# A change to a kernel

A Trainium2 kernel in raw Bass. Each change is traced through the code before it is run; then its result is given, and at the end why.

## The inputs

From the reference program:

~~~python
D_MODEL = 1024
BATCH = 1
SEQ = 512
DEPTH = 1
CHUNK = 64
D_MIX = D_MODEL
HEAD_DIM = 64
ATT_WIDTH = 3 * D_MIX // 8
ATT_HEADS = ATT_WIDTH // HEAD_DIM
ATT_PAST_CHUNKS = 8
ATT_BAND = (ATT_PAST_CHUNKS + 1) * CHUNK
REL_CLIP = 128
ML_WIDTH = 3 * D_MIX // 8
ML_HEADS = ML_WIDTH // HEAD_DIM
CONV_WIDTH = 4
GLA_WIDTH = D_MIX - ATT_WIDTH - ML_WIDTH
GLA_HEADS = 4
GLA_DV = GLA_WIDTH // GLA_HEADS
GLA_DK = GLA_DV // 2
GLA_KW = GLA_HEADS * GLA_DK
GLA_RANK = 16
GLA_TAU = 16.0
IN_SPLITS = (ATT_WIDTH, ATT_WIDTH, ATT_WIDTH, ATT_WIDTH,
             ML_WIDTH, ML_WIDTH, ML_WIDTH, ML_WIDTH, ML_HEADS, ML_HEADS, ML_WIDTH,
             GLA_KW, GLA_KW, GLA_WIDTH, GLA_RANK, GLA_WIDTH)
D_IN = sum(IN_SPLITS)
EPS = 1e-6
NEG = -1e30
DEPTH_2 = 2
MEM_LEN = 256
N_MIXERS = 3
N_MIX_HEADS = 12
MIX_WIDTH = N_MIX_HEADS * HEAD_DIM
N_MEM_HEADS = 4
MEM_WIDTH = N_MEM_HEADS * HEAD_DIM
OUT_WIDTH = MIX_WIDTH + MEM_WIDTH
Q_BLOCK = 128
MLA_Q_RANK = 256
MLA_KV_RANK = 128
def setup_inputs(seed=0):
    out = dict(first_inputs(seed))
    for name, value in second_inputs(seed + 1).items():
        if name != "x":
            out[name + "_2"] = value
    return out
def setup_inputs(seed=0):
    import zlib
    import numpy as np
    out = dict(_drawn_inputs(seed))
    spreads = {}
    factors = {'b_alpha': 3.353,
     'rel_bias': 8.0,
     'mem_norm_2': 8.0,
     'mem_q_gain_2': 8.0,
     'mem_k_gain_2': 8.0,
     'fox_q_gain_2': 3.997,
     'fox_k_gain_2': 4.813,
     'mla_qa_norm_2': 8.0,
     'mla_kva_norm_2': 5.508,
     'mla_q_gain_2': 8.0,
     'mla_k_gain_2': 8.0,
     'ffn_conv_b_2': 5.606}
    for name, (base, spread) in spreads.items():
        noise = np.random.default_rng([zlib.crc32(name.encode()), seed]).standard_normal(out[name].shape)
        drawn = base * np.exp(spread * noise) if base else spread * noise
        out[name] = jnp.asarray(drawn.astype(out[name].dtype))
    for name, factor in factors.items():
        out[name] = (out[name] * factor).astype(out[name].dtype)
    return out
~~~

## The kernel

This version passes the check below. Parts that the changes do not touch are left out, as marked.

~~~python
import itertools
from contextlib import ExitStack, contextmanager
import numpy as np
import concourse.bass as bass
from concourse import mybir
F32 = mybir.dt.float32
F32R = mybir.dt.float32r
BF16 = mybir.dt.bfloat16
I32 = mybir.dt.int32
ALU = mybir.AluOpType
ACT = mybir.ActivationFunctionType
AX = mybir.AxisListType.X
MUL, ADD, SUB, MAX, MIN = ALU.mult, ALU.add, ALU.subtract, ALU.max, ALU.min
P = 128
# ... lines 15 to 68 left out
OFFSET = {}
_at = 0
for _key, _c in CHUNKS.items():
# ... lines 72 to 81 left out
class Signal:
    def __init__(self, K, sem):
        self.K, self.sem, self.n = K, sem, 0
    def up(self, *names, frees=(), by=1):
        self.n += by
        for name in names:
            assert self.K.counting or self.K.value[name] == (self, self.n), name
            self.K.value[name] = (self, self.n)
        for name in frees:
            self.K.freed.setdefault(name, {})[id(self)] = (self, self.n)
        return self.sem, by
    def last(self):
        return self, self.n
class Waits:
    def __init__(self, e, K):
        self.e, self.K, self.seen = e, K, {}
    def wait_ge(self, signal, value):
        if value > self.seen.get(id(signal), 0):
            self.seen[id(signal)] = value
            self.e.wait_ge(signal.sem, value)
class Ring:
    def __init__(self, K, buffers, place=None):
        self.K, self.buffers, self.place, self.n = K, buffers, {} if place is None else place, 0
        K.rings.append(self)
# ... lines 106 to 111 left out
    def take(self, q, name):
        b = self.buffers[self.n % len(self.buffers)]
        self.n += 1
        self.place[name] = b
        return b.take(q, name)
    def __getitem__(self, name):
        return self.place.get(name, self.buffers[0]).t
class Buffer:
    def __init__(self, K, t, after=()):
        self.K, self.t, self.after, self.holder = K, t, after, None
    def take(self, q, name):
        if self.holder is not None:
            for signal, value in self.K.freed.get(self.holder, {}).values():
                q.wait_ge(signal, value)
            assert self.K.counting or self.holder in self.K.freed, (self.holder, name)
        else:
            for event in self.after:
                q.wait_ge(*self.K.at(event))
        self.holder = name
        return self.t
class Counted:
    def then_inc(self, sem, by):
        return self
class Counting:
    ins = Counted()
    def wait_ge(self, sem, value):
        pass
# ... lines 139 to 144 left out
    def at(self, name):
        if self.counting:
            return self.value.get(name, (self.pe, 0))
        return self.value[name]
    def bank(self, name):
        return self.in_bank.get(name, self.RA.buffers[0]).t
# ... lines 151 to 173 left out
def sp_load(e, q, K):
# ... lines 175 to 178 left out
    src = K.d["wts"][OFFSET[key]:OFFSET[key] + P * w].rearrange("(p w) -> p w", p=P)
    if i >= 3:
        q.wait_ge(*K.at(("wlo", i - 3)))
    e.dma_start(K.stage[i % 3][:, 0:w], src).then_inc(*K.wts_in[i % 3].up(("staged", i), by=16))
# ... lines 183 to 205 left out
        K.nhi, K.hi_at = (i + 1, 0) if last else (i, p.stop)
# ... lines 207 to 214 left out
        K.nlo, K.lo_at = (i + 1, 0) if last else (i, p.stop)
# ... lines 216 to 219 left out
class Parts:
    def __init__(self, gen, hi, lo, base=0):
        self.gen, self.hi, self.lo, self.base = gen, hi, lo, base
def pe_fm(e, q, K, key, x, kt, n, ring=None, rows=P, name=None, mid=None):
    i, hi, lo = K.chunk(q, *key)
    o = (ring or K.RA).take(q, name or key)[0:rows, 0:n]
    for k in range(kt):
        q.wait_ge(*K.at((x.gen, "hi", k)))
        q.wait_ge(*K.at((x.gen, "lo", k)))
# ... lines 229 to 232 left out
def pe_tm(e, q, K, key, g, x, tiles, cols, mid=None):
    outs = []
    i, hi, lo = K.chunk(q, key, g, 0)
    for c in range(tiles):
        outs.append(K.RA.take(q, (key, g, "c", c))[:, 0:cols])
        for k in range(4):
            q.wait_ge(*K.at((x.gen, "hi", k)))
            q.wait_ge(*K.at((x.gen, "lo", k)))
# ... lines 241 to 247 left out
    for c in range(tiles):
        for k in range(4):
            q.wait_ge(*K.at((x.gen, "hi", k + 4)))
            q.wait_ge(*K.at((x.gen, "lo", k + 4)))
# ... lines 252 to 255 left out
def pe_tiles(e, q, K, key, g, x, tiles, cols, extra=None, soon=False):
    two = [K.chunk(q, key, g, half) for half in range(2)]
    def products(c, half):
# ... lines 259 to 262 left out
        for k in range(4 * half, 4 * half + 4):
            q.wait_ge(*K.at((x.gen, "hi", k)))
            q.wait_ge(*K.at((x.gen, "lo", k)))
# ... lines 266 to 279 left out
def pe_turn(e, q, K, name, src, tiles, ring=None):
    b = (ring or K.RA).take(q, name)
    for c in range(tiles):
        z = e.transpose(b[:, c * P:(c + 1) * P], src(c), K.ident[:])
    z.then_inc(*K.pe.up(name))
def act_hi(e, q, K, name, bank, hi, scale=None):
# ... lines 286 to 291 left out
def dve_lo(e, q, K, name, bank, made, lo, hi, scale=None):
# ... lines 293 to 299 left out
def act_rstd(e, q, K, name, o, i, n, frees=()):
    e.activation(o, i, ACT.Ln, scale=1.0 / n, bias=K.epsc[0:i.shape[0], 0:1]).then_inc(*K.act.up((name, "ln"), frees=frees))
    q.wait_ge(*K.at((name, "ln")))
    e.activation(o, o, ACT.Exp, scale=-0.5).then_inc(*K.act.up(name))
def act_token_squares(e, q, K, name, src, tiles, at, loaded):
    for c in range(tiles):
        for hf in range(2):
            t = K.tmp.take(q, (name, "junk", c, hf))
            q.wait_ge(*K.at((loaded, c)))
            e.activation(t[:], src[:, c, hf * 512:(hf + 1) * 512], ACT.Square,
# ... lines 310 to 323 left out
    def mset(name, ap, v, after=None):
# ... lines 325 to 355 left out
def sp_init(e, q, K):
# ... lines 357 to 364 left out
    for hh in range(6):
        src = K.d["rel_ext"][hh:hh + 1, 1:513]
        skew = bass.AP(tensor=src.tensor, offset=src.offset, ap=[[1, P], [1, 512]])
# ... lines 368 to 474 left out
def act_sigmoid_ln(e, q, K, name, t, src, made):
    q.wait_ge(*K.at(made))
    e.activation(t, src, ACT.Exp, scale=-1.0).then_inc(*K.act.up((name, "exp")))
    q.wait_ge(*K.at((name, "exp")))
    e.activation(t, t, ACT.Ln, bias=1.0).then_inc(*K.act.up((name, "ln")))
def act_sigmoid(e, q, K, name, t, src, made):
    act_sigmoid_ln(e, q, K, name, t, src, made)
    q.wait_ge(*K.at((name, "ln")))
    e.activation(t, t, ACT.Exp, scale=-1.0).then_inc(*K.act.up((name, "sig")))
def act_den(e, q, K):
# ... lines 485 to 512 left out
    e.activation(K.gts[0:12, :], b[0:12, :], ACT.Identity, bias=K.bg[:, 0:1]).then_inc(*K.act.up("gts"))
# ... lines 514 to 524 left out
    for c in range(4):
        if c == 0:
            t = K.tmp.take(q, "al")
            q.wait_ge(*K.at("alrow"))
            e.activation(t[:], K.bank("alrow")[:], ACT.Identity, bias=K.col("b_alpha")).then_inc(
# ... lines 530 to 548 left out
    for c in range(4):
# ... lines 550 to 553 left out
        e.activation(K.G[:, c, :], K.G[:, c, :], ACT.Ln, bias=1.0).then_inc(*K.act.up(("mo", "ln", c)))
# ... lines 555 to 588 left out
def dve_den(e, q, K):
# ... lines 590 to 625 left out
    for c in range(4):
# ... lines 627 to 638 left out
        if c == 2:
            q.wait_ge(*K.at("aj"))
            e.tensor_tensor_scan(K.Am, ones6, K.aj[:], 0.0, MUL, MAX).then_inc(*K.dve.up("Am"))
# ... lines 642 to 727 left out
        q.wait_ge(*K.at(("gg", "silu", c)))
        q.wait_ge(*K.pool.last())
        e.tensor_tensor(K.gg[:, c, :], K.gg[:, c, :], K.ggn[:], MUL).then_inc(*K.pool.up(("gg", c)))
        yield
def pool_masks(e, q, K):
    q.wait_ge(*K.at(("att", "fin", 2)))
    q.wait_ge(*K.pool.last())
    for i, b in enumerate(K.kl.buffers + K.ql.buffers):
        q.wait_ge(*K.pool.last())
        e.memset(b.t[:], 0.0).then_inc(*K.pool.up("levels0" if i == 3 else ("levels0", i)))
    q.wait_ge(*K.pool.last())
    e.memset(K.msk[:], 0.0).then_inc(*K.pool.up("msk0"))
    for li in range(2, 7):
        s = 64 >> li
        nb = P // (2 * s)
        v4 = K.msk[:, li - 2, :].rearrange("p (a b s) -> p a b s", a=nb, b=2)[:, :, 1, :]
        q.wait_ge(*K.pool.last())
        e.memset(v4, 1.0).then_inc(*K.pool.up(("msk", li, 0)))
        q.wait_ge(*K.at(("msk", li, 0)))
        e.affine_select(out=v4, in_=v4, pattern=[[-2 * s, nb], [0, s]], compare_op=ALU.is_ge, fill=0.0, base=0,
                        channel_multiplier=1).then_inc(*K.pool.up(("msk", li, 1)))
        q.wait_ge(*K.at(("msk", li, 1)))
        e.affine_select(out=v4, in_=v4, pattern=[[2 * s, nb], [0, s]], compare_op=ALU.is_ge, fill=0.0, base=s - 1,
                        channel_multiplier=-1).then_inc(*K.pool.up(("msk", li)))
        if li > 3:
            pool_decay(e, q, K, DECAYS[li - 4])
        yield
def sp_again(e, q, K):
    x = K.d["x"].rearrange("a (c p) n -> p (a c) n", p=P)
    mem = K.d["mem_2"].rearrange("a (c p) n -> p (a c) n", p=P)
    q.wait_ge(*K.at(("ml", "y", 5)))
    e.dma_start(K.fgr[:], K.d["final_g"].rearrange("(a n) -> a n", a=1).to_broadcast([P, D])).then_inc(
        *K.late_in.up("fgr", by=16))
    yield
    q.wait_ge(*K.at(("gl", "B", LEVELS[-1], 3)))
    for c in range(4):
        e.dma_start(K.xt[:, c, :], x[:, c, :]).then_inc(*K.again_in.up(*["x2_in"] * (c == 3), by=16))
    q.wait_ge(*K.at(("gl", "O", 3)))
    for c in range(2):
        e.dma_start(K.memt[:, c, :], mem[:, c, :]).then_inc(*K.mem_in[c].up(("mem_in", c), by=16))
    yield
class Head:
    def __init__(self, q, k, v, width, ready, v_ready, causal=False, bias=None, prep=None, low=None, add=None,
                 paired=False, tri=None, factor=None):
        self.q, self.k, self.v, self.width, self.ready, self.v_ready = q, k, v, width, ready, v_ready
# ... lines 773 to 779 stand in the diff
        self.out_bank = out_bank
        self.items = []
        for h in range(0, len(heads), 2):
            order = [(i, s) for i in range(4) for s in range(2)] if heads[h].paired else [(i, s) for s in range(2) for i in range(4)]
            self.items += [(h + s, i) for i, s in order]
        if given:
            assert sorted(given) == sorted(self.items)
            self.items = given
        self.first = {h: min(t for t, item in enumerate(self.items) if item[0] == h) for h in range(len(heads))}
        self.begin = {min(self.first[h], self.first[h + 1]): h // 2 for h in range(0, len(heads), 2)}
        self.last = [max(t for t, item in enumerate(self.items) if item[0] // 2 == p) for p in range(len(heads) // 2)]
        self.given, self.pta = given, pta
        self.steps = range(-2, len(self.items) + 8)
    def n(self, t):
# ... lines 794 to 802 stand in the diff
                return self.heads[h].prep, "qk"[t - t0 + 4]
        return None
    def done(self, t):
        return self.last.index(t) if t in self.last else None
    def turned_on_act(self, t):
        return self.st is not None or (self.pta is not None and self.items[t][0] < 4)
    def post(self, t):
        return self.done(t - 7) if self.gen else None
# ... lines 811 to 817 stand in the diff
                q.wait_ge(*K.at(r))
            z[t] = e.matmul(b[:, 0:n], H.q(i), H.k(n), start=True, stop=not (H.causal or H.low or H.add or H.tri))
        for t, i, H, n, b in at:
            if H.low:
                e.matmul(b[:, 0:n], H.q(i), H.low(i, n)[1], start=False, stop=False)
        for t, i, H, n, b in at:
            if H.low:
                z[t] = e.matmul(b[:, 0:n], H.low(i, n)[0], H.k(n), start=False, stop=not (H.causal or H.add or H.tri))
        for t, i, H, n, b in at:
            if H.add:
                e.matmul(b[:, 0:n], *H.add(n), start=False, stop=False)
            if H.causal:
                q.wait_ge(*K.at("maskb"))
                z[t] = e.matmul(b[:, n - P:n], K.identb[:], K.maskb[:], start=False, stop=True)
        for part in range(2):
            for t, i, H, n, b in at:
                if H.tri:
                    o = n - P + 64 * part
                    z[t] = e.matmul(b[:, o:o + 64], *H.tri(part), start=False, stop=part == 1)
        for t, i, H, n, b in at:
            z[t].then_inc(*K.pe.up((A.name, "S", t), frees=H.prep(None) if H.prep and i == 3 else ()))
    def turn(t):
        n = A.n(t)
        b = A.T.take(q, (A.name, "T", t))
        q.wait_ge(*K.at((A.name, "P", t)))
        for j in range(n // P):
            z = e.transpose(b[:, j * P:(j + 1) * P], A.P[A.name, "P", t][:, j * P:(j + 1) * P], K.ident[:])
        z.then_inc(*K.pe.up((A.name, "T", t), frees=[(A.name, "P", t)]))
    def pv(t):
        h, i = A.items[t]
        n = A.n(t)
        if t in A.begin:
            A.O.go_on_at(A.out_bank(h // 2))
            A.O.take(q, (A.name, "O", h // 2))
        at = ((h % 2) * 4 + i) * 64
        o = K.bank((A.name, "O", h // 2))[:, at:at + 64]
        q.wait_ge(*K.at((A.name, "pt", t)))
        for j in range(n // P):
            for r in A.heads[h].v_ready(j):
                q.wait_ge(*K.at(r))
            z = e.matmul(o, A.pt[A.name, "pt", t][:, j * P:(j + 1) * P], A.heads[h].v(j), start=j == 0, stop=j == n // P - 1)
        z.then_inc(*K.pe.up((A.name, "pv", t), frees=[(A.name, "pt", t)]))
    for t in A.steps:
        late = 0 <= t < N and A.R is not None and A.items[t][0] >= 4
        if 0 <= t < N and A.scored(t) and not late:
            score(A.scored(t))
        if 3 <= t <= N + 2:
            turn(t - 3)
        if 5 <= t <= N + 4:
            pv(t - 5)
        p = A.post(t)
        if p is not None:
            q.wait_ge(*K.at((A.name, "fin", p)))
            b = A.T.take(q, (A.name, "yT", p))
            for c in range(4):
                z = e.transpose(b[:, c * P:(c + 1) * P], A.y[A.name, "y", p][:, c, :], K.ident[:])
            z.then_inc(*K.pe.up((A.name, "yT", p), frees=[(A.name, "y", p)]))
        if A.prep(t):
            prep, which = A.prep(t)
            name, src, nz = prep(which)
            b = A.R.take(q, (name, "T"))
            for r in nz:
                q.wait_ge(*K.at(r))
            for c in range(4):
                z = e.transpose(b[0:96, c * P:(c + 1) * P], src(c), K.ident[:])
            z.then_inc(*K.pe.up((name, "T")))
        if late:
            score(A.scored(t))
        yield
def act_att(e, q, K, A):
    N = len(A.items)
    def soft(t):
# ... lines 890 to 896 stand in the diff
            m = A.mx[:, h, i:i + 1]
            q.wait_ge(*K.at(made))
            q.wait_ge(*K.at((A.name, "mx0", t)))
            e.activation(m, m, ACT.Identity, scale=factor).then_inc(*K.act.up((A.name, "mx", t)))
# ... lines 901 to 907 stand in the diff
        if 3 <= t <= N + 2 and A.turned_on_act(t - 3):
            n = A.n(t - 3)
            o = (A.pt if A.pta is None else A.pta).take(q, (A.name, "pt", t - 3))
            act_evac(e, q, K, (A.name, "pt", t - 3), (A.name, "T", t - 3), o[:, 0:n], K.bank((A.name, "T", t - 3))[:, 0:n])
        if A.prep(t):
            prep, which = A.prep(t)
            name, scale, r = prep(which + "h")
            hi = K.mring[which].take(q, name)
            for x in r:
                q.wait_ge(*K.at(x))
            q.wait_ge(*K.at((name, "T")))
            e.activation(hi[0][:], K.bank((name, "T"))[0:96, :], ACT.Identity, scale=scale).then_inc(*K.act.up((name, "hi")))
        p = A.post(t)
        if p is not None:
            kt = (p + 6) % 8
            act_hi(e, q, K, (A.gen, "hi", kt), (A.name, "yT", p), K.hhi[:, kt, :])
        yield
def dve_att(e, q, K, A):
    N = len(A.items)
    def soft(t):
        h, i = A.items[t]
        n, m = A.n(t), A.mx[:, h, i:i + 1]
        if A.heads[h].bias:
            s = A.st.take(q, (A.name, "s", t))
            q.wait_ge(*K.at("U"))
            q.wait_ge(*K.at((A.name, "S", t)))
            e.tensor_tensor_reduce(s[:, 0:n], K.bank((A.name, "S", t))[:, 0:n], A.heads[h].bias(n), 1.0, -3e38, ADD, MAX,
                                   m).then_inc(*K.dve.up((A.name, "mx0", t), frees=[(A.name, "S", t)]))
            q.wait_ge(*K.at((A.name, "mx0", t)))
# ... lines 937 to 943 stand in the diff
        rr = A.rs[:, 2 * p:2 * p + 2, :]
        if tiles[0] == 0:
            q.wait_ge(*K.at((A.name, "pv", A.last[p])))
            e.reciprocal(rr, rr).then_inc(*K.dve.up((A.name, "rr", p)))
            if A.y is not None:
                A.y.take(q, (A.name, "y", p))
            q.wait_ge(*K.at((A.name, "rr", p)))
        for i in tiles:
            ov = b[:, :].rearrange("p (h i n) -> p h i n", h=2, i=4)[:, :, i, :]
            e.tensor_tensor(A.out(p, i), ov, rr[:, :, i:i + 1].to_broadcast([P, 2, 64]), MUL).then_inc(
                *K.dve.up((A.name, "fin", p) if i == 3 else (A.name, "fin", p, i), frees=[(A.name, "O", p)] * (i == 3)))
    late = 0 if A.st is not None else 1
    for t in A.steps:
        if late <= t < N + late:
            soft(t - late)
        p = A.post(t - 1)
        if p is not None:
            kt = (p + 6) % 8
            dve_lo(e, q, K, (A.gen, "lo", kt), (A.name, "yT", p), (A.gen, "hi", kt), K.hlo[:, kt, :], K.hhi[:, kt, :])
        if 3 <= t <= N + 2 and not A.turned_on_act(t - 3):
            n = A.n(t - 3)
            o = A.pt.take(q, (A.name, "pt", t - 3))
            dve_evac(e, q, K, (A.name, "pt", t - 3), (A.name, "T", t - 3), o[:, 0:n], K.bank((A.name, "T", t - 3))[:, 0:n])
        if A.prep(t - 1):
            prep, which = A.prep(t - 1)
            name, scale, r = prep(which + "h")
            hi, lo = K.mring[which][name]
            q.wait_ge(*K.at((name, "hi")))
            e.scalar_tensor_tensor(out=lo[:], in0=K.bank((name, "T"))[0:96, :], scalar=scale, in1=hi[:].bitcast(F32),
                                   op0=MUL, op1=SUB).then_inc(*K.dve.up((name, "lo"), frees=[(name, "T")]))
        for wait, tiles in ((6, (2, 3)), (5, (0, 1))):
            if A.done(t - wait) is not None:
                finish(A.done(t - wait), tiles)
        yield
def att_heads(K):
    def head(h):
        hf, m = half(h), h // 2
        def bias(n):
            base = K.U[:, h, n - 1:n]
            return bass.AP(tensor=base.tensor, offset=base.offset, ap=[base.ap[0], [-1, n]])
        return Head(lambda i: K.aqh[hf, m, i * P:(i + 1) * P], lambda n: K.akh[hf, m, 0:n],
                    lambda j: K.av[:, j, h * 64:(h + 1) * 64], lambda i: P * (i + 1),
                    [("aqh", m), ("aql", m), ("akh", m), ("akl", m)], lambda j: [("av", j)], bias=bias,
                    low=lambda i, n: (K.aql[hf, m, i * P:(i + 1) * P], K.akl[hf, m, 0:n]), paired=True)
    return [head(h) for h in range(6)]
def act_log_sigmoid(e, q, K, name, src, rows):
    t = K.tmp.take(q, (name, "ls"))[0:rows, :]
    q.wait_ge(*K.at((name, "pre")))
    e.activation(t, src, ACT.Abs).then_inc(*K.act.up((name, "abs")))
# ... lines 993 to 995 left out
    e.activation(t, t, ACT.Ln, bias=1.0).then_inc(*K.act.up((name, "ln")))
def dve_log_sigmoid(e, q, K, name, src, rows):
    q.wait_ge(*K.at((name, "ln")))
    e.scalar_tensor_tensor(out=src, in0=src, scalar=0.0, in1=K.tmp[name, "ls"][0:rows, :], op0=MIN, op1=SUB).then_inc(
# ... lines 1000 to 1007 left out
def pe_ml(e, q, K):
    for u in range(ML_STEPS):
# ... lines 1010 to 1015 left out
        at = [(h, J, K.RS1.take(q, ("ml", "S", h, J))) for h, J in ml_pair(u)]
        for h, J, b in at:
# ... lines 1018 to 1020 left out
            e.matmul(b[:, 0:n], K.cqk[half(h), 3 + h // 2, J * P:(J + 1) * P], K.cqk[half(h), h // 2, J * P:T],
                     start=True, stop=True).then_inc(*K.pe.up(("ml", "S", h, J)))
# ... lines 1023 to 1037 left out
def act_ml(e, q, K):
    for u in range(ML_STEPS):
        for h, J in ml_pair(u):
# ... lines 1041 to 1045 left out
            e.activation(t[:, 0:n], K.bank(("ml", "A", h))[:, J * P:T], ACT.Exp, scale=-1.0,
                         bias=K.acol[:, J, h:h + 1]).then_inc(
# ... lines 1048 to 1062 left out
def dve_ml(e, q, K):
    for u in range(ML_STEPS):
        for h, J in ml_pair(u):
# ... lines 1066 to 1069 left out
            q.wait_ge(*K.at(("ml", "S", h, J)))
            q.wait_ge(*K.at(("ml", "d", h, J)))
            e.scalar_tensor_tensor(out=K.scs["ml", "s", h][:, OFF[J]:OFF[J] + n], in0=K.bank(("ml", "S", h, J))[:, 0:n],
                                   scalar=0.125, in1=K.dts["ml", "d", h, J][:, 0:n], op0=MUL, op1=MUL).then_inc(
                *K.dve.up(("ml", "s", h, J), frees=[("ml", "S", h, J), ("ml", "d", h, J)]))
        for h in range(6):
            if u == ml_out(h):
# ... lines 1077 to 1079 left out
                e.tensor_tensor(den.unsqueeze(2), den.unsqueeze(2), K.ecol[:, :, h:h + 1], MAX).then_inc(
# ... lines 1081 to 1086 left out
            if u == ml_out(h) + 1:
                q.wait_ge(*K.at(("ml", "q", h)))
                e.tensor_reduce(K.small[:, 32 + 4 * h:36 + 4 * h],
                                K.tmp["ml", "q", h][:, 0:256].rearrange("p (i n) -> p i n", i=4),
                                AX, ADD).then_inc(*K.dve.up(("ml", "qsum", h), frees=[("ml", "q", h)]))
# ... lines 1092 to 1115 left out
def dve_level(e, q, K, li):
# ... lines 1117 to 1128 left out
    else:
        J = li - 8
# ... lines 1131 to 1142 left out
def act_level(e, q, K, li):
# ... lines 1144 to 1151 left out
    else:
        J = li - 8
        q.wait_ge(*K.at(("gl", "nref", li)))
        e.activation(t[:, 0:P], K.bT[:, J * P:(J + 1) * P], ACT.Exp, scale=-1.0,
                     bias=K.bT[:, J * P + 127:J * P + 128]).then_inc(*K.act.up(("gl", "e0", li)))
        e.activation(t[:, P:T - J * P], K.bT[:, (J + 1) * P:T], ACT.Exp, bias=K.nref[:, J:J + 1]).then_inc(
# ... lines 1158 to 1166 left out
def pe_gla(e, q, K):
# ... lines 1168 to 1208 left out
    for i in range(4):
        b = K.RG.take(q, ("gl", "O", i))
        for h in range(4):
            o = b[:, h * 64:(h + 1) * 64]
            for J in range(i):
                q.wait_ge(*K.at(("gl", "AX", J, h)))
# ... lines 1215 to 1227 left out
    at = slice(32 * a, 32 * a + 32)
    return K.ATT[at, :, :, at], K.ATD[at]
def act_gla(e, q, K):
    for at_i, li in enumerate(LEVELS):
        if li >= 8:
            n = (11 - li) * P
            q.wait_ge(*K.at(("ml", "y", 5)))
            for h in (0, 2):
                act_evac(e, q, K, ("gl", "AX", li - 8, h), ("gl", "B", li, h), K.AXT[li - 8][:, h, :], K.bank(("gl", "B", li, h))[:, 0:n])
# ... lines 1237 to 1259 left out
def dve_masks(e, q, K):
    for li in (7, 2, 3, 4, 5, 6):
        if li < 7:
            q.wait_ge(*K.at(("msk", li)))
        src = K.msk[:, li - 2, :] if li < 7 else K.ident[:]
        e.tensor_reduce(K.cut[:, li - 2, :], src.rearrange("p (a n) -> p n a", a=4), AX, ADD).then_inc(*K.dve.up(("cut", li)))
# ... lines 1266 to 1273 left out
def dve_gla(e, q, K):
    for at_i, li in enumerate(LEVELS):
        for h in range(4):
            b = K.bank(("gl", "B", li, h))
            if li >= 8:
                n = (11 - li) * P
                q.wait_ge(*K.at(("ml", "y", 5)))
                if h % 2:
                    dve_evac(e, q, K, ("gl", "AX", li - 8, h), ("gl", "B", li, h), K.AXT[li - 8][:, h, :], b[:, 0:n])
# ... lines 1283 to 1314 left out
    for i in range(4):
# ... lines 1316 to 1318 left out
        e.tensor_reduce(K.small[:, 64 + 4 * i:68 + 4 * i], K.tmp["gl", "sq", i][:, 0:256].rearrange("p (h n) -> p h n", h=4),
                        AX, ADD).then_inc(*K.dve.up(("gl", "sum", i), frees=[("gl", "sq", i)]))
# ... lines 1321 to 1375 left out
def act_wo1(e, q, K):
# ... lines 1377 to 1387 left out
    for n, (gi, c) in enumerate(ITEMS):
# ... lines 1389 to 1391 left out
        if gi == 0 and c == 2:
            act_token_squares(e, q, K, "mem", K.memt, 2, 160, "mem_in")
            q.wait_ge(*K.at(("mem", "sum")))
# ... lines 1395 to 1421 left out
def dve_wo1(e, q, K):
# ... lines 1423 to 1431 left out
    for n, (gi, c) in enumerate(ITEMS):
# ... lines 1433 to 1439 left out
        if gi == 0 and c == 2:
            dve_token_sums(e, q, K, "mem", 2, 160)
# ... lines 1442 to 1456 left out
    r, rs = K.small[:, 136:140], K.small[:, 140:144]
    q.wait_ge(*K.at(("wo1", "w", 2, 3, "sum")))
    e.tensor_reduce(K.small[:, 128:136].rearrange("p (c v) -> p c v", c=4), K.sqs, AX, ADD).then_inc(*K.dve.up(("wo1", "sums")))
    q.wait_ge(*K.at(("wo1", "r")))
    e.tensor_tensor(rs, K.small[:, 129:136:2], r, MUL).then_inc(*K.dve.up(("wo1", "sums1")))
    q.wait_ge(*K.at(("wo1", "sums1")))
    e.tensor_tensor(rs, rs, r, MUL).then_inc(*K.dve.up(("wo1", "sums2")))
    q.wait_ge(*K.at(("wo1", "s")))
    e.tensor_tensor(rs, rs, r, MUL).then_inc(*K.dve.up(("wo1", "rs")))
    yield
    q.wait_ge(*K.at(("wo1", "rs")))
# ... lines 1468 to 1483 left out
def act_square(e, q, K, s, k, parts=None):
# ... lines 1485 to 1513 left out
    name, at = GAINS[s]
    e.activation(K.xu[0][:, m, :], K.xT[:, m, :], ACT.Identity, scale=K.col(name, at + m)).then_inc(*K.act.up((("u", s), "hi", m)))
def dve_scaled(e, q, K, s, m):
    name, at = GAINS[s]
# ... lines 1518 to 1520 left out
def pe_norm(e, q, K, s):
    x = Parts(("u", s), *K.xu)
    K.RA.go_on_at(0)
    for n, key in enumerate(PAIRS[s]):
        i, hi, lo = K.chunk(q, *key)
        o = K.RA.take(q, key)
        for k in range(8):
            q.wait_ge(*K.at((x.gen, "hi", k)))
            q.wait_ge(*K.at((x.gen, "lo", k)))
# ... lines 1530 to 1534 left out
def act_norm(e, q, K, s, gen):
# ... lines 1536 to 1538 left out
    for k in range(8):
        if k == 4:
            yield
        q.wait_ge(*K.at((gen, "n", k)))
        e.copy(K.hhi[:, k, :], K.tmpd[gen, k][:]).then_inc(*K.act.up((gen, "hi", k)))
    yield
def dve_norm(e, q, K, s, gen):
    def low(k):
        q.wait_ge(*K.at((gen, "hi", k)))
        e.tensor_tensor(K.hlo[:, k, :], K.tmpd[gen, k][:], K.hhi[:, k, :].bitcast(F32), SUB).then_inc(
            *K.dve.up((gen, "lo", k), frees=[(gen, k)]))
    gname, g0 = GAINS[s]
    for k in range(8):
        if k == 4:
            yield
        t = K.tmpd.take(q, (gen, k))
        q.wait_ge(*K.at(("rb", s)))
        e.scalar_tensor_tensor(out=t[:], in0=K.xT[:, k, :], scalar=K.col(gname, g0 + k), in1=K.hold["rb", s][:], op0=MUL,
                               op1=MUL).then_inc(*K.dve.up((gen, "n", k)))
# ... lines 1558 to 1573 left out
    at = FV[g][0] - 1536
    n = min(FV[g][1], 768 - at)
    return K.fv[:, c, at:at + n], n
def pe_fox(e, q, K):
    x = Parts("h2", K.hhi, K.hlo)
    def values(g, c, part, chunk):
# ... lines 1580 to 1582 left out
        for k in range(k0, k0 + kt):
            q.wait_ge(*K.at((x.gen, "hi", k)))
            q.wait_ge(*K.at((x.gen, "lo", k)))
# ... lines 1586 to 1638 left out
def act_fox(e, q, K):
# ... lines 1640 to 1664 left out
    for g in range(2):
        if g:
            q.wait_ge(*K.at("ffT"))
            e.activation(K.fpre[:], K.bank("ffT")[0:12, :], ACT.Identity, bias=K.fb[:, 0:1]).then_inc(
# ... lines 1669 to 1747 left out
                    base=-1, channel_multiplier=1).then_inc(*K.pool.up("below1"))
    q.wait_ge(*K.pool.last())
    e.memset(K.below[0:1, 0:64], 1.0).then_inc(*K.pool.up("below2"))
    q.wait_ge(*K.pool.last())
    e.memset(K.below[64:65, 64:128], 1.0).then_inc(*K.pool.up("below"))
    q.wait_ge(*K.pool.last())
    e.memset(K.later[:], NEG).then_inc(*K.pool.up("later0"))
    q.wait_ge(*K.pool.last())
    e.affine_select(out=K.later[:], in_=K.later[:], pattern=[[1, P]], compare_op=ALU.is_ge, fill=0.0, base=0,
                    channel_multiplier=-1).then_inc(*K.pool.up("later"))
def pool_fox(e, q, K):
    def low(j):
        hi, lo, g = fox_out(K, j)
        if lo is not None:
            q.wait_ge(*K.at(("fh", j)))
            q.wait_ge(*K.pool.last())
            e.tensor_tensor(lo, K.tmp["fr", j][:], hi.bitcast(F32), SUB).then_inc(*K.pool.up(("fl", j), frees=[("fr", j)]))
    yield
    q.wait_ge(*K.pool.last())
    e.memset(K.cb[:].bitcast(F32), 0.0).then_inc(*K.pool.up("cb0"))
    pool_tri(e, q, K)
    pool_part(e, q, K, K.sq0, ("fsq", 0))
    yield
    for j in range(1, 14):
        pool_part(e, q, K, K.sq0, ("fsq", j))
        low(j - 1)
        yield
    low(13)
    yield
def mem_heads(K, l, mqT):
    def head(h):
        return Head(lambda i: mqT[half(h), h // 2, i * P:(i + 1) * P], lambda n: K.kmg[half(h), h // 2, :],
                    lambda j: K.vmem[:, j, h * 64:(h + 1) * 64], lambda i: 256,
                    [("mqT" if l == 0 else "mqT1", h // 2), ("kmg", l)], lambda j: [("vmem", j)], paired=True)
    return [head(h) for h in range(4)]
def fox_heads(K):
    def head(h):
        hf, m = half(h), h // 2
        return Head(lambda i: K.fqh[hf, m, i * P:(i + 1) * P], lambda n: K.fkh[hf, m, 0:n],
                    lambda j: K.fv[:, j, h * 64:(h + 1) * 64], lambda i: P * (i + 1),
                    [("fh", 2 + m), ("fl", 2 + m), ("fh", 8 + m), ("fl", 8 + m), ("cb", 96), "selr", "later"],
                    lambda j: [("fv", j, g) for g in range(1 + (h < 6))],
                    low=lambda i, n: (K.fql[hf, m, i * P:(i + 1) * P], K.fkl[hf, m, 0:n]),
                    add=lambda n: (K.selr[hf, h:h + 1].to_broadcast([64, P]), K.cb[hf, 0:n]), paired=True,
                    tri=lambda part: (K.below[hf, 64 * (h % 2) + 64 - 64 * part:64 * (h % 2) + 192 - 64 * part],
# ... lines 1793 to 1803 stand in the diff
LATE = 5
def pe_out(e, q, K, l):
    x = Parts(f"o{l}", K.hhi, K.hlo)
    s = 1 + 2 * l
    early = [k for k in range(8) if k != LATE]
    def begin(m):
        return (m, *K.chunk(q, f"wo{l}", m), K.RA.take(q, (f"wo{l}", m)))
    def products(tile, ks, first=False, last=False):
        m, i, hi, lo, b = tile
        for k in ks:
            q.wait_ge(*K.at((x.gen, "hi", k)))
            q.wait_ge(*K.at((x.gen, "lo", k)))
            z = mm3(e, b[:], hi[:, k, :], lo[:, k, :], x.hi[:, k, :], x.lo[:, k, :], first and k == ks[0], last and k == ks[-1])
        if last:
            z.then_inc(*K.pe.up((f"wo{l}", m), K.used(i)))
    def sums(m):
        if m == 0:
            K.STAT.take(q, ("stat", s))
        pe_sum_parts(e, q, K, K.sqo[l], ("sq", s, m), K.bank(("stat", s))[:], K.onesr, m == 0, False, ("sum", s, m))
    K.RA.go_on_at(0)
    t0 = begin(0)
    products(t0, early, first=True)
    yield
    t1 = begin(1)
    products(t1, early[0:4], first=True)
    products(t0, [LATE], last=True)
    products(t1, early[4:] + [LATE], last=True)
    yield
    for m in range(2, 8):
        t = begin(m)
        products(t, range(4), first=True)
        if m == 2:
            sums(0)
        products(t, range(4, 8), last=True)
        sums(m - 1)
        yield
def out_steps():
    return [()] + [(0, 1)] + [(m,) for m in range(2, 8)]
def act_out(e, q, K, l):
    for ms in out_steps():
        for m in ms:
            act_square(e, q, K, 1 + 2 * l, m, K.sqo[l])
            act_scaled(e, q, K, 1 + 2 * l, m)
        yield
# ... lines 1848 to 1866 left out
    up, down, (ahi, alo, cr) = f"up{l}", f"down{l}", K.ff[l]
# ... lines 1868 to 1899 left out
def act_ffn(e, q, K, l):
    up, down, (ahi, alo, cr) = f"up{l}", f"down{l}", K.ff[l]
    def conv(key, ch):
# ... lines 1903 to 1905 left out
        e.activation(t[:], divided(K, 1 + 2 * l, key) if first else K.bank(key)[:], ACT.Identity, scale=K.col(f"cw{l}", 3 * ch + 2), bias=K.col(f"cb{l}", ch)).then_inc(
# ... lines 1907 to 1951 left out
    up, down, (ahi, alo, cr) = f"up{l}", f"down{l}", K.ff[l]
# ... lines 1953 to 1993 left out
    up, down, (ahi, alo, cr) = f"up{l}", f"down{l}", K.ff[l]
# ... lines 1995 to 2053 left out
def dve_rope(e, q, K):
# ... lines 2055 to 2067 left out
    for w, (quarter, shift) in enumerate(((0.0, 0.0), (0.25, float(np.pi / 2)))):
# ... lines 2069 to 2083 left out
        e.tensor_scalar(r, r, -lim, None, MAX).then_inc(*done((w, 7)))
# ... lines 2085 to 2262 left out
def dve_group(e, q, K, j):
    qt, kt = K.grp[j]
    rq, rk = K.r16[:, 2 * j, :], K.r16[:, 2 * j + 1, :]
    def sums(name, r, c):
        q.wait_ge(*K.at((name, j, c, "sq")))
        e.tensor_reduce(r[:, 4 * c:4 * c + 4], K.tsq[name, j, c, "sq"][:, 0:384].rearrange("p (h n) -> p h n", h=4), AX,
# ... lines 2269 to 2348 left out
    at = [((i + 0.5) / n, k, name) for k, (name, n) in enumerate(parts) for i in range(n)]
# ... lines 2350 to 2397 left out
def run(e, q, K, signal, stages, ahead=None, behind=None):
    begun = {}
    for g, name in enumerate(SCHEDULE):
        K.step = g
# ... lines 2402 to 2416 left out
    for name, stage in begun.items():
# ... lines 2418 to 2420 left out
    K.nchunk = 0
# ... lines 2422 to 2432 left out
    K.nhi = K.hi_at = 0
# ... lines 2434 to 2445 left out
    K.nlo = K.lo_at = 0
# ... lines 2447 to 2469 left out
    K.nload = 0
# ... lines 2471 to 2476 left out
def memory(nc, K, ctx):
    def sb(name, shape, dt=F32, scope=ctx):
        return scope.enter_context(nc.sbuf_tensor(name, shape, dt))
# ... lines 2480 to 2491 left out
    K.in_bank = {}
    K.RA, K.STAT = Ring(K, banks[0:7], K.in_bank), Ring(K, banks[7:8], K.in_bank)
    K.RS, K.RT, K.RO = (Ring(K, b, K.in_bank) for b in (banks[0:4], banks[4:6], banks[6:8]))
    K.RS1, K.RT1, K.RO1 = (Ring(K, b, K.in_bank) for b in (banks[0:3], banks[3:5], banks[5:6]))
    K.RS2, K.RT2, K.RO2, K.RO0 = (Ring(K, b, K.in_bank) for b in (banks[0:2], banks[2:4], banks[4:6], banks[4:5]))
    K.RG, K.RP = (Ring(K, b, K.in_bank) for b in (banks[0:6], banks[6:8]))
    K.RQ, K.RH, K.RS3 = (Ring(K, b, K.in_bank) for b in (banks[2:4], [banks[3], banks[7]], banks[0:3]))
    K.ident, K.identb, K.maskb = sb("ident", [P, P]), sb("identb", [P, P], BF16), sb("maskb", [P, P], BF16)
    K.zerob = sb("zerob", [P, P], BF16)
    K.ones, K.blk = sb("ones", [P, P]), sb("blk", [P, P])
    K.onesr, K.blkr = sb("onesr", [P, P], F32R), sb("blkr", [P, P], F32R)
    K.epsc, K.vc, K.small = sb("epsc", [P, 1]), sb("vc", [P, NVEC]), sb("small", [P, 256])
    K.sqs = K.small[:, 96:128].rearrange("p (c v g) -> p c v g", c=4, v=2)
    K.fb, K.sinT, K.cosT = sb("fb", [12, 1]), sb("sinT", [P, 4, 16]), sb("cosT", [P, 4, 16])
    K.gs, K.gs1, K.gq96 = sb("gs", [P, 4]), sb("gs1", [P, 1]), sb("gq96", [96, 2])
    ctx.enter_context(nc.sbuf_tensor("phase", [P, 96], F32, align_bytes=512))
    K.stage = [sb(f"wstage{i}", [P, CAP]) for i in range(3)]
    K.whi = [sb(f"whi{i}", [P, CAP], F32R) for i in range(3)]
    K.wlo = [sb(f"wlo{i}", [P, CAP], F32R) for i in range(3)]
    with ExitStack() as s:
        K.hhi, K.hlo = sb("hhi", [P, 8, T], F32R, s), sb("hlo", [P, 8, T], F32R, s)
# ... lines 2513 to 2517 left out
    K.xT = sb("xT", [P, 8, T])
    K.tmp = ring("tmp", 5, [P, T])
    K.tmpd = Ring(K, [Buffer(K, b.t) for b in K.tmp.buffers[3:5]])
    K.hold = ring("hold", 1, [P, T])
    K.kmn, K.kmg, K.vmem = sb("kmn", [P, 2, 256]), sb("kmg", [P, 2, 256]), sb("vmem", [P, 2, 256])
    K.yt = K.xT[:].rearrange("p a b -> p (a b)").rearrange("p (c n) -> p c n", c=4)
    K.fr = K.hold.buffers[0].t[0:6, :]
    K.Fsum = K.em = K.kmg[0:6].rearrange("p a b -> p (a b)")
    with above(0) as s:
        K.bT, K.gts, K.aj = sb("bT", [P, T], scope=s), sb("gts", [70, T], scope=s), sb("aj", [6, T], scope=s)
        K.Am = K.gts[64:70, :]
        K.gml, K.ggn, K.wal = sb("gml", [P, 384], scope=s), sb("ggn", [P, 256], scope=s), sb("wal", [48, P], scope=s)
        K.bg, K.acol, K.ecol = sb("bg", [12, 1], scope=s), sb("acol", [P, 4, 6], scope=s), sb("ecol", [P, 4, 6], scope=s)
        K.mden, K.nref = sb("mden", [P, 6, 4], scope=s), sb("nref", [P, 3], scope=s)
        mx, rs = sb("att_mx", [P, 6, 4], scope=s), sb("att_rs", [P, 6, 4], scope=s)
    with above(10240) as s:
        K.mva, K.cqk, K.G = sb("mva", [P, 4, 6, 65], scope=s), sb("cqk", [P, 6, T], scope=s), sb("G", [P, 4, 384], scope=s)
    with above(10240) as s:
        K.mh, K.ml = sb("mh", [P, 8, 256], F32R, s), sb("ml", [P, 8, 256], F32R, s)
        K.memt = sb("memt", [P, 2, D], scope=s)
    with above(10240) as s:
        K.ATT, K.gg = sb("ATT", [P, 4, 4, P], scope=s), sb("gg", [P, 4, 256], scope=s)
        K.AXT = [sb(f"AX{J}", [P, 4, (3 - J) * P], scope=s) for J in range(3)]
    with above(35328) as s:
        K.aqh, K.aql, K.akh, K.akl = (sb(n, [P, 3, T], F32R, s) for n in ("aqh", "aql", "akh", "akl"))
        K.av, K.U = sb("av", [P, 4, 384], scope=s), sb("U", [P, 6, 512], scope=s)
        K.att = Attention("att", att_heads(K), (K.RS2, K.RT2, K.RO2, None, K.RS2), ring("att_P", 3, [P, T], s), ring("att_pt", 3, [P, T], s),
                          ring("att_s", 2, [P, T], s), mx, rs,
                          lambda p, i: K.yt[:, i, p * P:(p + 1) * P].rearrange("p (h n) -> p h n", h=2))
    with above(35328) as s:
        K.dts, K.scs, K.hm = ring("dt", 3, [P, T], s), ring("scm", 4, [P, 1280], s), sb("hm", [P, 4, 6, 64], scope=s)
        K.kl, K.ql, K.lt = ring("kl", 2, [P, T], s, ["levels0"]), ring("ql", 2, [P, T], s, ["levels0"]), ring("lt", 3, [P, T], s)
        K.gq, K.gk, K.gv = sb("gq", [P, T], scope=s), sb("gk", [P, T], scope=s), sb("gv", [P, 4, 256], scope=s)
        K.msk, K.cut = sb("msk", [P, 5, P], scope=s), sb("cut", [P, 6, 32], scope=s)
        K.ATD = K.msk[:, 0:4, :].rearrange("p c (h n) -> p c h n", h=4)
    with above(35328) as s:
        K.lt8 = Ring(K, ring("lt8", 3, [P, T], s, [("ml", "y", 5)]).buffers, K.lt.place)
    for n in (47616, 64000):
        with above(n) as s:
            K.lt.buffers += ring(f"lt{n}", 2, [P, T], s, [("ml", "y", 5)]).buffers
    with above(2048) as s:
        K.fgr = sb("fgr", [P, D], scope=s)
    with above(35328) as s:
        K.yh, K.yl = sb("yh", [P, 8, T], F32R, s), sb("yl", [P, 8, T], F32R, s)
        K.xt = sb("xt", [P, 4, D], scope=s)
    with above(35328) as s:
        K.u, K.x1 = sb("u", [P, 4, D], scope=s), sb("x1", [P, 4, D], scope=s)
    with above(90624) as s:
        K.hg = sb("hg", [P, 4, 4, 64], scope=s)
    with ExitStack() as s:
        K.fqh, K.fql, K.fkh, K.fkl = (sb(n, [P, 6, T], F32R, s) for n in ("fqh", "fql", "fkh", "fkl"))
        K.fv, late = sb("fv", [P, 4, 768], scope=s), ("x1T", 7)
        y = ring("y0_", 2, [P, 4, P], s, [late])
        pt = ring("fox_pt", 1, [P, T], s, [late])
        K.ffr = sb("ffr", [P, 128], scope=s)[:, 0:48].rearrange("p (c n) -> p c n", c=4)
        K.mqT, K.cum, K.fpre = sb("mqT", [P, 2, T], scope=s), sb("cum", [12, T], scope=s), sb("fpre", [12, T], scope=s)
        K.cb, K.selr = sb("cb", [P, T], F32R, s), sb("selr", [P, 16], F32R, s)[:, 0:12]
        K.below, K.later = sb("below", [P, 256], BF16, s), sb("later", [P, P], BF16, s)
        sb("fill2", [P, 48], scope=s)
        with ExitStack() as s2:
            K.sq0 = pairs("sq0", 2, [P, T], s2)
        with ExitStack() as s2:
            with ExitStack() as s3:
                pt.buffers += ring("fox_pt1", 2, [P, T], s3, [("fs", 13)]).buffers
                K.foxatt = Attention("fox", mem_heads(K, 0, K.mqT) + fox_heads(K), (K.RS, K.RT, K.RO, None, K.RS), K.tmp, pt, None, sb("fox_mx", [P, 16, 4], scope=s3),
# ... lines 2583 to 2589 stand in the diff
        K.xu = tuple(sb(f"x{p}", [P, 8, T], F32R, s) for p in "hl")
    with above(58880) as s:
        K.xd = sb("xd", [P, 2, T], scope=s)
    def feed_forward(l):
        with ExitStack() as s:
            ahi, alo = sb(f"ahi{l}", [P, 11, T], F32R, s), sb(f"alo{l}", [P, 11, T], F32R, s)
            cr = ring(f"cr{l}_", 4, [P, T], s)
            if l == 0:
                K.posi, K.posf, K.ivf = sb("posi", [P, 4], I32, s), sb("posf", [P, 4], scope=s), sb("ivf", [P, 16], scope=s)
                K.ang, K.kk, K.rr = sb("ang", [P, 4, 16], scope=s), sb("kk", [P, 4, 16], scope=s), sb("rr", [P, 2, 4, 16], scope=s)
                K.sqf = pairs("sqf", 1, [P, T], s)
            else:
                K.ob = [Buffer(K, sb(f"ob{i}", [P, 4, P], scope=s)) for i in range(2)]
                K.ob_ring = Ring(K, K.ob)
            return ahi, alo, cr
    K.ff = [feed_forward(0)]
    with ExitStack() as s:
        K.grp = [(queries0, keys0)] + [tuple(sb(f"{n}t{i}", [P, 4, 4, 96], scope=s) for n in "qk") for i in (1, 2)]
        K.vts = [sb(f"vt{i}", [P, 4, 4, 64], scope=s) for i in range(3)]
        K.mqT1 = sb("mqT1", [P, 2, T], scope=s)
        K.lhi, K.llo = sb("lhi", [P, 3, T], F32R, s), sb("llo", [P, 3, T], F32R, s)
        K.krr, K.krt = sb("krr", [P, 4, 32], scope=s), sb("krt", [P, 4, 4, 16], scope=s)
        held = K.hold.buffers[0].t
        K.r4 = [K.krt[:]] + [held[:, o:o + 256].rearrange("p (c h n) -> p c h n", c=4, h=4) for o in (0, 256)]
        K.r4 += [sb("r43", [P, 4, 4, 16], scope=s)[:]]
        K.r16 = sb("r16", [P, 6, 16], scope=s)
        K.mring = {n: pairs(f"m{n}", 2, [96, T], s) for n in "qk"}
        y1 = ring("y1_", 2, [P, 4, P], s)
        with ExitStack() as s2:
            K.tmpl = ring("tmpl", 2, [P, T], s2)
            K.tsq = Ring(K, [Buffer(K, b.t, [("llo", 2), "krT"]) for b in K.tmpl.buffers])
            pt = ring("mla_pt", 3, [P, T], s2)
            K.mlaatt = Attention("mla", mem_heads(K, 1, K.mqT1) + mla_heads(K), (K.RS2, K.RT, K.RO, K.RQ, K.RS3), K.tmp, pt, None, sb("mla_mx", [P, 16, 4], scope=s2),
                                 sb("mla_rs", [P, 16, 4], scope=s2),
                                 lambda p, i: y1["mla", "y", p][:, i, :].rearrange("p (h n) -> p h n", h=2), "o1", y1,
                                 out_bank=lambda p: 0 if p < 2 else (p + 1) % 2)
    K.ff.append(feed_forward(1))
def build(nc, d, out):
    K = Kernel()
    K.d, K.out = d, out
    K.rings, K.value, K.freed, K.order, K.first_step, K.last_step = [], {}, {}, [], [], {}
    with ExitStack() as ctx:
        def signal(name):
            return Signal(K, ctx.enter_context(nc.semaphore(name)))
        K.pe, K.act, K.dve, K.pool = (signal(n) for n in ("product", "scalar_made", "vector_made", "pool_made"))
        K.wts_in = [signal(f"staged{i}") for i in range(3)]
        K.consts_in, K.bias_in, K.gates_in = signal("consts_in"), signal("bias_in"), signal("gates_in")
        K.again_in, K.late_in = signal("again_in"), signal("late_in")
        K.x_in, K.mem_in = [signal(f"x_in{c}") for c in range(4)], [signal(f"mem_in{c}") for c in range(2)]
        K.stored = [signal("stored0"), signal("stored1")]
        signals = [K.pe, K.act, K.dve, K.pool, K.consts_in, K.bias_in, K.gates_in, K.again_in, K.late_in, *K.wts_in, *K.x_in, *K.mem_in, *K.stored]
        memory(nc, K, ctx)
        def start():
            for s in signals:
                s.n = 0
            for r in K.rings:
                r.start()
        K.counting = True
# ... lines 2648 to 2650 left out
        K.counting = False
# ... lines 2652 to 2667 left out
def lay_out(inputs):
    a = {k: np.asarray(v) for k, v in inputs.items()}
# ... lines 2670 to 2700 left out
    return {k: np.ascontiguousarray(v) for k, v in out.items()}
def kernel(**inputs):
# ... lines 2703 to 2706 left out
    d = {k: nc.dram_tensor(f"in_{k}", v.shape, mybir.dt.from_np(v.dtype), kind="ExternalInput").ap()
         for k, v in arrays.items()}
    out = nc.dram_tensor("out_0", (1, T, D), F32, kind="ExternalOutput").ap()
    build(nc, d, out)
    r = run_bass_kernel_spmd(nc, [{f"in_{k}": v for k, v in arrays.items()}], core_ids=[0])
    return r.results[0]["out_0"]
~~~

## The check

Each version is built for the chip and then run in the instruction-level simulator with its race detector on. The run must end, and the outputs must be finite and agree with the reference within bounds. A version can fail by a data race, a semaphore race, a deadlock, NaN or inf, wrong values, a read of memory that it has not written, or a refusal by the build. The simulator fills memory that was never written with NaN and refuses most reads of bytes that still belong to an earlier tile.

## Change 1, to the kernel above

~~~diff
--- before.py
+++ after.py
@@ -773,7 +773,8 @@
         self.causal, self.bias, self.prep, self.low, self.add, self.paired = causal, bias, prep, low, add, paired
         self.tri, self.factor = tri, factor
 class Attention:
-    def __init__(self, name, heads, rings, P, pt, st, mx, rs, out, gen=None, y=None, given=None, pta=None, out_bank=lambda p: p % 2):
+    def __init__(self, name, heads, rings, P, pt, st, mx, rs, out, gen=None, y=None, given=None, pta=None, out_bank=lambda p: p % 2, joined=()):
+        self.joined = joined
         self.name, self.heads, self.pt, self.st, self.mx, self.rs = name, heads, pt, st, mx, rs
         self.out, self.gen, self.y, self.P = out, gen, y, P
         self.S, self.T, self.O, self.R, self.S4 = rings
@@ -794,9 +795,21 @@
         h, i = self.items[t]
         return self.heads[h].width(i)
     def scored(self, t):
+        if self.items[t] in self.joined:
+            return []
         if self.heads[self.items[t][0]].paired:
-            return [t, t + 1] if self.items[t][0] % 2 == 0 else []
+            if self.items[t][0] % 2:
+                return []
+            return [t, t + 1] + [t + 2, t + 3] * self.shared(t)
         return [t]
+    def shared(self, t):
+        return t + 2 < len(self.items) and self.items[t + 2] in self.joined
+    def lead(self, t):
+        return t - 2 if self.items[t] in self.joined else t
+    def scores(self, K, t):
+        a = self.lead(t)
+        o = self.n(a) if a < t else 0
+        return K.bank((self.name, "S", a))[:, o:o + self.n(t)]
     def prep(self, t):
         for h, t0 in self.first.items():
             if self.heads[h].prep is not None and t - t0 in (-4, -3):
@@ -811,7 +824,10 @@
 def pe_att(e, q, K, A):
     N = len(A.items)
     def score(ts):
-        at = [(t, A.items[t][1], A.heads[A.items[t][0]], A.n(t), (A.S4 if A.items[t][0] < 4 else A.S).take(q, (A.name, "S", t))) for t in ts]
+        for t in ts:
+            if A.lead(t) == t:
+                (A.S4 if A.items[t][0] < 4 else A.S).take(q, (A.name, "S", t))
+        at = [(t, A.items[t][1], A.heads[A.items[t][0]], A.n(t), A.scores(K, t)) for t in ts]
         z = {}
         for t, i, H, n, b in at:
             for r in H.ready:
@@ -890,7 +906,7 @@
         h, i = A.items[t]
         n = A.n(t)
         p = A.P.take(q, (A.name, "P", t))
-        src = A.st[A.name, "s", t] if A.heads[h].bias else K.bank((A.name, "S", t))
+        src = A.st[A.name, "s", t] if A.heads[h].bias else A.scores(K, t)
         factor = 1.0
         if A.heads[h].factor:
             factor, made = A.heads[h].factor(i)
@@ -901,7 +917,7 @@
         q.wait_ge(*K.at((A.name, "mx", t)))
         e.activation(p[:, 0:n], src[:, 0:n], ACT.Exp, bias=A.mx[:, h, i:i + 1], scale=factor,
                      accum_out=A.rs[:, h, i:i + 1]).then_inc(
-            *K.act.up((A.name, "P", t), frees=[(A.name, "s" if A.heads[h].bias else "S", t)]))
+            *K.act.up((A.name, "P", t), frees=[(A.name, "s", t) if A.heads[h].bias else (A.name, "S", A.lead(t))] * (not A.shared(t))))
     for t in A.steps:
         if 1 <= t <= N:
             soft(t - 1)
@@ -937,7 +953,9 @@
             e.tensor_scalar(m, m, -1.0, None, MUL).then_inc(*K.dve.up((A.name, "mx", t)))
         else:
             q.wait_ge(*K.at((A.name, "S", t)))
-            e.tensor_reduce(m, K.bank((A.name, "S", t))[:, 0:n], AX, MAX, negate=True).then_inc(
+            if A.lead(t) < t:
+                q.wait_ge(*K.at((A.name, "P", A.lead(t))))
+            e.tensor_reduce(m, A.scores(K, t), AX, MAX, negate=True).then_inc(
                 *K.dve.up((A.name, "mx0" if A.heads[h].factor else "mx", t)))
     def finish(p, tiles):
         b = K.bank((A.name, "O", p))
@@ -1793,11 +1811,11 @@
                                       K.later[hf, hf]))
     return [head(h) for h in range(12)]
 def fox_order():
-    mem = [[(h + s, i) for s in range(2)] for h in (0, 2) for i in range(4)]
+    mem = [[(h + s, i + k) for k in range(2) for s in range(2)] for h in (0, 2) for i in (0, 2)]
     out = []
     for h in range(4, 16, 2):
         for i in range(4):
-            if i == 0 or (i == 2 and h < 8):
+            if i == 0 and h < 12:
                 out += mem.pop(0)
             out += [(h, i), (h + 1, i)]
     return out
@@ -2583,7 +2601,8 @@
                                      sb("fox_rs", [P, 16, 4], scope=s3),
                                      lambda p, i: y["fox", "y", p][:, i, :].rearrange("p (h n) -> p h n", h=2), "o0", y, fox_order(),
                                      Ring(K, ring("fox_pta", 3, [P, 256], s3, [("fs", 13)]).buffers, pt.place),
-                                     lambda p: 0 if p < 2 else 1)
+                                     lambda p: 0 if p < 2 or p == 6 else 1,
+                                     {(h, i) for h in range(4) for i in (1, 3)} | {(h, 1) for h in range(4, 16)})
     with above(0) as s:
         K.sqo = [pairs(f"sq2{l}", 1, [P, T], s, [(n, "pv", 63), (n, "fin", 7)]) for l, n in enumerate(("fox", "mla"))]
     with above(58880) as s:
~~~

### Trace

1. The diff, hunk by hunk.
- `Attention.__init__` gains `joined` and stores it.
- `scored` returns nothing for a joined item, and returns four items when `t + 2` is joined. `shared`, `lead` and `scores` place a joined item in its lead's PSUM bank, at column `n(lead)`.
- `score` takes a bank for leads only and builds `b` from `A.scores(K, t)`.
- ACT `soft` reads `scores`. It frees `("S", lead)`, and only when the item is not shared.
- DVE `soft` waits for `("P", lead)` before reducing a joined item.
- `fox_order` emits mem items in fours.
- Fox passes an `out_bank` that sends p = 6 to bank 0, and a joined set: (h,1) and (h,3) for h < 4, and (h,1) for h = 4..15.

2. Item order. `mem` holds four quads: (0,0),(1,0),(0,1),(1,1), then i = 2,3, then the same for heads 2 and 3. They are popped at h = 4, 6, 8, 10, so none is left over. Items 0-3 are mem, 4-11 heads 4/5, 12-15 mem, 16-23 heads 6/7, 24-27 mem, 28-35 heads 8/9, 36-39 mem, 40-47, 48-55, 56-63. That is 64 items, so `sorted(given) == sorted(self.items)` holds. Every joined item sits exactly two after its lead: 2 after 0, 6 after 4, 62-63 is (14,3),(15,3) and is unjoined.

3. Widths. A mem quad puts 256 + 256 = 512 fp32 columns in a bank. A fox quad puts 128 + 256 = 384. Both fit the 2 KiB bank, and item 2 occupies columns 256:512.

4. Could the S ring stall? `K.RS` has four banks. Step 0 takes banks 0 and 1, step 4 takes 2 and 3, and step 8 takes bank 0 again, held by `("S", 0)`. That name is freed by item 2's Exp, issued in ACT step 3, because `shared(2)` tests item 4, which is not joined. Item 3 frees `("S", 1)` in step 4. Item 0 passes `frees` times zero, so it cannot release the bank early. For a later case, step 10 reuses the banks of items 4/5, freed by items 6/7 in steps 7 and 8. The `assert` on `K.freed` is met.

5. Does the new DVE wait deadlock? DVE `soft(2)` runs in step 3 and waits for `("P", 0)`. That is ACT `soft(0)` in step 1, which needs only `("mx", 0)` from DVE step 1. No cycle results. The wait keeps DVE's read of columns 256:512 apart from ACT's read of columns 0:256 in the same bank.

6. Is PE's write of the joined half also kept apart from DVE's read of the lead half? `score([0,1,2,3])` issues, for mem heads, one `e.matmul(b[:, 0:n], H.q(i), H.k(n), start=True, stop=...)` each. Mem heads have no low, add or tri, so these are z[0]..z[3]. Each gets its own increment: `z[t].then_inc(*K.pe.up((A.name, "S", t)...))`. With pe.n = V, item 0 is V+1 and item 2 is V+3.
DVE's reduce for item 0 does `q.wait_ge(*K.at((A.name, "S", t)))`, which is V+1, and reads bank 0 columns 0:256. The `lead(t) < t` wait is skipped for the lead itself. At V+1, z[2] may still be about to write bank 0 columns 256:512 on the same partitions.

7. Could an earlier DVE wait already cover V+3? In each step PE issues `turn(t - 3)` after the score, and a DVE copy of that turn would wait past all four matmuls. For lead 12, item 9 is a fox item evacuated by DVE in step 12, so item 12's reduce is ordered. For lead 0, `3 <= t` is false and there is no turn. For lead 4, the turn is item 1, and `turned_on_act` gives it to ACT because its head is below 4. DVE steps 0, 1, 4 and 5 have no `done` or `post` event either. Leads 0 and 4 are therefore uncovered by the attention code. The interleaving of other stages stands in left-out lines.

8. What the overlap means. The Trainium skill's PSUM page states that a TensorE write and a VectorE read of one bank and quadrant collide even at disjoint columns, and that guarding must be by bank. z[1] is one 256-column matmul, after which z[2] starts, while DVE needs roughly 256 cycles plus fixed latency at 0.96 GHz. The accesses can readily overlap, and nothing printed orders them.

9. At lead 4 the same hole appears in the tri phase. The `part == 1` matmul of item 4 is z[4] and signals, then items 5, 6 and 7 follow. Item 6 writes the bank that DVE may already be reducing for item 4.

10. Accumulation within a fox quad. The first loop issues `start=True` for items 4, 5, 6, 7. Item 4 sets written bits on columns 0:128. Item 6's `start=True` is in the same bank, and by the same skill page it clears the bits of the whole 2 KiB bank over the quadrants written. Item 4's first low product, `start=False`, then overwrites columns 0:128 instead of adding. The second low product, the `add` and `tri` terms accumulate on that. The q_hi·k_hi product is lost for i = 0 of all twelve fox heads. The scores stay finite and are wrong for tokens 0..127. Mem heads survive, since each has a single matmul and clearing bits leaves data alone.

11. Output banks. p = 0 ends at item 15 and p = 1 first does its pv for item 24. p = 6 starts at item 48 in bank 0, after p = 1 ended at 39. p = 7 uses bank 1 after p = 5 ended at 47, with pv(56) in step 61 and the finish of p = 5 in steps 52 and 53. The `y` ring alternates: p = 2 is taken in step 16 and turned in step 18, p = 0 is taken in step 20. These hold.

12. MLA keeps `joined=()`, so `scored`, `lead` and the frees reduce to the earlier behaviour.

13. Weighing. Two faults stand. The unordered PE write and DVE read of one PSUM bank is met at item 0, during the run. The lost main product is certain too, but comes later, at item 6's `start=True`. A detector that judges by bank should report the first fault before any comparison. If it judged only by bytes, or a left-out stage ordered the pair, the second fault would still stand. The forecast is a data race in the form of a PSUM bank conflict.

Verdict before the run: it fails with a data race (chance of passing: 3 in 100).

### Result

The version failed with a data race.

~~~text
PsumBankConflict: PSUM bank conflict (core 0): DVE READ(bank0) and the earlier PE WRITE(bank0) both use PSUM bank 0, partitions 0-31, and nothing orders them: the earlier instruction is PE instruction #2857 and engine DVE is only synchronized with PE instructions through #2855.
Prior Instruction I-3202 :  PE Matmult out=[dt.float32@bank0_set+256:[[512, 128], [1, 256]]] in=[dt.float32@kmg_set:[[512, 64], [1, 256]], dt.float32@mqT_set+128:[[1024, 64], [1, 128]]] start_tensor_calc=True stop_tensor_calc=True tile_size=(64, 128) tile_position=(0, 0)  update:S[product]++1
Current Instruction I-12524 : DVE TensorReduce wait:S[product]>=303 out=[dt.float32@fox_mx_set:[[64, 128], [1, 1]]] in=[dt.float32@bank0_set:[[512, 128], [1, 256]]] op=AluOpType.max axis=AxisListType.X negate=True  update:S[vector_made]++1
~~~

## Trying a fix

Step 6 found it: PE #2857 is z[2] into bank0+256, while DVE's item-0 reduce waits only for product 303, through #2855. A shared lead must wait for ("S", t + 2). Step 10's lost products need the lead pair finished before the joined pair's start=True.

~~~diff
--- before.py
+++ after.py
@@ -877,5 +877,6 @@
         late = 0 <= t < N and A.R is not None and A.items[t][0] >= 4
         if 0 <= t < N and A.scored(t) and not late:
-            score(A.scored(t))
+            score(A.scored(t)[0:2])
+            score(A.scored(t)[2:4])
         if 3 <= t <= N + 2:
             turn(t - 3)
@@ -953,5 +954,5 @@
             e.tensor_scalar(m, m, -1.0, None, MUL).then_inc(*K.dve.up((A.name, "mx", t)))
         else:
-            q.wait_ge(*K.at((A.name, "S", t)))
+            q.wait_ge(*K.at((A.name, "S", t + 2 * A.shared(t))))
             if A.lead(t) < t:
                 q.wait_ge(*K.at((A.name, "P", A.lead(t))))
~~~

DVE now reads a lead only after its joined half is written; PE issues both in step t, DVE reduces in step t + 1, so no cycle arises. Finishing each lead's accumulation first makes the later bit clearing harmless, as among the serial groups in the O bank. The second call takes no bank, and an empty slice issues nothing. Left-out stages sharing PSUM or order remain the main risk, a small one. Chance of passing: 88 in 100.

The patched version passed the check.

The run confirms that the two hunks together pass the check; the patched version was not run on a chip. The wait cures the race at its source, and every shared lead goes through it. The split of `score` was not tested alone, and the lost product stays unproven by a run. Given up are a lead's reduction overlapping its joined product and the interleaving of four items; bank sharing stays.

## Why change 1 failed

By the Trainium skill's PSUM page, and by the message, PSUM is guarded by bank and quadrant, not by address. The page measures a TensorE write against a VectorE read as `PSUM_COLLISION` with mostly wrong read data, so a chip is exposed to harm. Before the change each item took its own bank, so the item's own count was enough.

The trace in hindsight. The forecast was right. Steps 6 and 7 decided it and hold. Step 7 left stages in left-out lines open, and the message's "nothing orders them" settles that for lead 0. Lead 4 in step 9 is likely the same fault, but the message does not name it. Step 10's lost product follows from the skill page's bit-clearing rule; no run showed it, because the conflict came first. The patched version finishes the lead pair before the joined pair starts, so it does not have that order.

To carry over. When two tiles share a PSUM bank in the same quadrants, check that each access by one engine is ordered, in either direction, against each access by another engine, whatever the columns. Check also that no `start=True` for one tile falls inside the other tile's open accumulation group.
